# A change to a kernel

A Trainium2 kernel in raw Bass. Each change is traced through the code before it is run; then its result is given, and at the end why.

## The inputs

From the reference program:

~~~python
D_MODEL = 1024
BATCH = 1
SEQ = 512
DEPTH = 2
N_META = 16
EXPAND = 2
D_INNER = EXPAND * D_MODEL
N_A = DEPTH // 2
N_B = DEPTH - N_A
GLA_HEADS = 4
GLA_DK_TOTAL = D_INNER // 2
GLA_HEAD_K = GLA_DK_TOTAL // GLA_HEADS
GLA_HEAD_V = D_INNER // GLA_HEADS
GLA_GATE_RANK = 16
GLA_GATE_NORMALIZER = 16.0
GLA_CHUNK = 16
GLA_IN_COLS = 2 * GLA_DK_TOTAL + D_INNER + GLA_GATE_RANK + D_INNER
FOX_HEADS = 16
FOX_HEAD_DIM = D_INNER // FOX_HEADS
FOX_BLOCK = 128
FOX_IN_COLS = 2 * D_INNER
KV_COLS = 2 * D_INNER + FOX_HEADS
RMS_EPS = 1e-6
NEG_INF = -1e30
kernel_name = "gla_fox_yoco_meta_hybrid"
_drawn_inputs = setup_inputs
def setup_inputs(seed: int = 0) -> dict:
    key = jax.random.key(seed)
    ks = jax.random.split(key, 16)
    f32 = jnp.float32
    nrm = lambda k, shape, scale: jax.random.normal(k, shape, f32) * scale
    return {
        "x": nrm(ks[0], (BATCH, SEQ, D_MODEL), 1.0),
        "meta_tokens": nrm(ks[1], (N_META, D_MODEL), 1.0),
        "norm_g": 1.0 + nrm(ks[2], (DEPTH, D_MODEL), 0.02),
        "gla_w_in": nrm(ks[3], (N_A, D_MODEL, GLA_IN_COLS), D_MODEL ** -0.5),
        "gla_w_gate_up": nrm(ks[4], (N_A, GLA_GATE_RANK, GLA_DK_TOTAL), GLA_GATE_RANK ** -0.5),
        "gla_b_gate": nrm(ks[5], (N_A, GLA_DK_TOTAL), 0.02),
        "gla_head_norm_g": 1.0 + nrm(ks[6], (N_A, GLA_HEAD_V), 0.02),
        "gla_w_out": nrm(ks[7], (N_A, D_INNER, D_MODEL), 0.5 * D_INNER ** -0.5),
        "kv_norm_g": 1.0 + nrm(ks[8], (D_MODEL,), 0.02),
        "fox_w_kv": nrm(ks[9], (D_MODEL, KV_COLS), D_MODEL ** -0.5),
        "fox_b_forget": nrm(ks[10], (FOX_HEADS,), 0.02),
        "fox_w_in": nrm(ks[11], (N_B, D_MODEL, FOX_IN_COLS), D_MODEL ** -0.5),
        "fox_w_out": nrm(ks[12], (N_B, D_INNER, D_MODEL), 0.5 * D_INNER ** -0.5),
        "final_norm_g": 1.0 + nrm(ks[13], (D_MODEL,), 0.02),
    }
def setup_inputs(seed=0):
    import zlib
    import numpy as np
    out = dict(_drawn_inputs(seed))
    spreads = {}
    factors = {'norm_g': 4.274,
     'gla_b_gate': 8.0,
     'gla_head_norm_g': 8.0,
     'kv_norm_g': 8.0,
     'fox_b_forget': 8.0,
     'final_norm_g': 2.746}
    for name, (base, spread) in spreads.items():
        noise = np.random.default_rng([zlib.crc32(name.encode()), seed]).standard_normal(out[name].shape)
        drawn = base * np.exp(spread * noise) if base else spread * noise
        out[name] = __import__('jax').numpy.asarray(drawn.astype(out[name].dtype))
    for name, factor in factors.items():
        out[name] = (out[name] * factor).astype(out[name].dtype)
    return out
~~~

## The kernel

This version passes the check below. Parts that the changes do not touch are left out, as marked.

~~~python
import concourse.bass as bass
from concourse import mybir
from contextlib import ExitStack
F32 = mybir.dt.float32
F32R = mybir.dt.float32r
I32 = mybir.dt.int32
ALU = mybir.AluOpType
ACT = mybir.ActivationFunctionType
AX = mybir.AxisListType
P = 128
D_MODEL = 1024
D_INNER = 2 * D_MODEL
META = 16
SEQ = 512
T = META + SEQ
HALF = T // 2
KT = D_MODEL // P
BLK = 128
NBLK = SEQ // BLK
# ... lines 20 to 23 left out
CT, VT = GLA_DK // P, GLA_DV // P
GLA_Q_SCALE = GLA_DK ** -0.5
GATE_NORM = 16.0
RANK = 16
FOX_HEADS = 16
FOX_Q_SCALE = (D_INNER // FOX_HEADS) ** -0.5
YT = D_INNER // P
# ... lines 31 to 46 left out
A_LAST = 1344
A_ALL = 1360
# ... lines 49 to 55 left out
AF_ALL = 1408
EXPS = ["qd", "kd", "q32", "k32", "q64", "k64", "kb", "qb", "eb", "qm", "km"]
DIFS = ["32", "64", "128", "end"]
MULS = ["qd", "q32", "q64", "qj3", "qj2", "qj1", "qj0", "qc2", "qc1", "qc0", "qm", "kd", "k32", "k64", "kb", "km"]
ROOTS = ["x", "h0", "h1", "h2", "h3", "x2", "first", "second"]
HS = SEQ // 2
WARM = 12
R_HI, R_MID, R_LO, R_ALL = 0, 32, 64, 64 + META
ROOT_AT, CUM_AT = 272, 432
# ... lines 65 to 71 stand in the diff
    more = [f"k{h + 1}", f"q{h + 1}"] if h + 1 < FOX_HEADS else []
    jobs = [f"r{h}"] + more[:1] + more[1:] + [f"a{h}"] + ([f"x{h + 1}"] if more else [])
    return jobs + ([f"v{h + 2}"] if h + 2 < FOX_HEADS else [])
JOBS = (["LOW"] + [j for h in range(GLA_HEADS) for j in gla_jobs(h)] + [f"W{d}" for d in range(KT)]
        + ["k0", "LOWF", "q0", "v0", "x0", "v1"] + [j for h in range(FOX_HEADS) for j in fox_step(h)] + [f"w{d}" for d in range(KT)])
JOB = {j: n for n, j in enumerate(JOBS)}
PLACE, BEFORE = {}, {}
_slots = 0
for _job in JOBS:
    if _job[0] == "A" or _job in ("G00", "G01"):
# ... lines 82 to 84 left out
    elif _job[0] in "XG" or _job in ("LOW", "K00", "LOWF"):
# ... lines 86 to 98 left out
def two(ap):
    return ap.rearrange("p (h n) -> p h n", h=2)
def program(nc, xT, consts, vecs, w_low, w_up, w_all, w_f, out):
    with ExitStack() as c:
        def sb(name, shape, dt=F32, on=c):
            return on.enter_context(nc.sbuf_tensor(name, shape, dt))
        def sem(name):
            return c.enter_context(nc.semaphore(name))
        psum = c.enter_context(nc.psum_tensor("psum", [P, 8 * BANK], F32))
        cst = sb("cst", [P, C_ALL])
        vec = sb("vec", [P, V_ALL])
# ... lines 110 to 114 left out
        y_lo = sb("y_lo", [P, YT, T], F32R)
# ... lines 116 to 119 left out
        rstd = sb("rstd", [P, T])
        rtok = sb("rtok", [P, NBLK + 1])
        f_raw = sb("f_raw", [P, KT, RANK])
        f_w = sb("f_w", [P, KT, 48], F32R)
        zeros = sb("zeros", [P, P])
        with ExitStack() as one:
# ... lines 126 to 130 left out
            s1 = sb("s1", [P, CT, T], F32, one)
            s2 = sb("s2", [P, CT, T], F32, one)
# ... lines 133 to 144 left out
            gv_hi = sb("gv_hi", [P, NBLK + 1, P], F32R, one)
            gv_lo = sb("gv_lo", [P, NBLK + 1, P], F32R, one)
            gsr = sb("gsr", [P, 2, T], F32, one)
            with ExitStack() as two_:
                g_hi = sb("g_hi", [P, A_ALL], F32R, two_)
                g_lo = sb("g_lo", [P, A_ALL], F32R, two_)
            with ExitStack() as two_:
                low_raw = sb("low_raw", [P, KT, RANK], F32, two_)
# ... lines 153 to 181 left out
        glow, glow_b = y[0:RANK, 11, :], y[0:RANK, 8, :]
        up = y[0:RANK, 9:11, :].rearrange("p a n -> p (a n)")[:, 0:D_INNER // 2]
        g_stack = y_lo[0:R_ALL, 12, :]
        up_stack = y_lo[0:R_ALL, 13:15, :].rearrange("p a n -> p (a n)")[:, 0:D_INNER // 2]
# ... lines 186 to 189 left out
        z_lo = y_lo[:, :, 0:SEQ]
# ... lines 191 to 197 left out
        def halves(b, rows=P):
            return psum[0:rows, b * BANK:(b + 2) * BANK].rearrange("p (h n) -> p h n", h=2)[:, :, 0:HALF]
        def slot(job):
            return PLACE[job]
        def joined(b):
            return psum[:, (b + 1) * BANK - BLK:(b + 1) * BANK + T - BLK]
        sums = nc.dram_tensor("sums", (FOX_HEADS, T), F32, kind="Internal").ap()
        x_loaded = [sem(f"x_loaded{k}") for k in range(KT)]
        w_loaded = [sem(f"w_loaded{n}") for n in range(LO_RING)]
        ones_loaded = sem("ones_loaded")
        first_loaded, first_hi, first_lo = (sem(n) for n in ("first_loaded", "first_hi", "first_lo"))
        vec_loaded, low_loaded, cst_loaded, up_loaded, f_loaded, stored = (
            sem(n) for n in ("vec_loaded", "low_loaded", "cst_loaded", "up_loaded", "f_loaded", "stored"))
        hi_made, lo_made = sem("hi_made"), sem("lo_made")
        job_done, half_done, sums_done, score_done, rtok_done, prob_done = (
# ... lines 213 to 224 stand in the diff
        fsq_made, facc_made = sem("fsq_made"), sem("facc_made")
        f_copied, f_sum, f_logit, f_abs, f_exp, f_ln, f_min, f_log, f_cum, cum_done, cum_made, sums_kept, sub_loaded, sub_made, pads = (
            sem(n) for n in ("f_copied", "f_sum", "f_logit", "f_abs", "f_exp", "f_ln", "f_min", "f_log", "f_cum", "cum_done",
                             "cum_made", "sums_kept", "sub_loaded", "sub_made", "pads"))
        kf_made, khi_made, klo_made, qf_made, qhi_made, qlo_made, biased = (
            sem(n) for n in ("kf_made", "khi_made", "klo_made", "qf_made", "qhi_made", "qlo_made", "biased"))
        fvt_made, fvhi_made, fvlo_made, fr_made, fsilu_made = (
            sem(n) for n in ("fvt_made", "fvhi_made", "fvlo_made", "fr_made", "fsilu_made"))
        max_made, prob_made, inv_made, prob_scaled, ahi_made, alo_made, fy_made, zhi_made, zlo_made = (
            sem(n) for n in ("max_made", "prob_made", "inv_made", "prob_scaled", "ahi_made", "alo_made", "fy_made", "zhi_made", "zlo_made"))
        o_made, osq_made, oacc_made, scaled, final_made, tail_done = (
            sem(n) for n in ("o_made", "osq_made", "oacc_made", "scaled", "final_made", "tail_done"))
        def wait_slot(pe, job):
            b = BEFORE[job]
            if b is None:
                return
            kind = b[0]
            if b == "LOW":
                pe.wait_ge(glow_summed, 1)
            elif b == "LOWF":
                pe.wait_ge(f_sum, 1)
# ... lines 246 to 253 stand in the diff
                    pe.wait_ge(k_made, 2 * h + n + 1)
                elif kind == "V":
                    pe.wait_ge(vt_made, 4 * h + n + 1)
                elif kind == "R":
                    pe.wait_ge(r_made, 4 * h + n + 1)
                elif kind == "X":
                    pe.wait_ge(vlo_made, 4 * h + n + 1)
                else:
# ... lines 262 to 288 left out
        def done(eng, job):
            eng.wait_ge(job_done, JOB[job] + 1)
        block = c.enter_context(nc.Block())
        @block.sync
        def _(sp):
            def load(n):
                if n >= LO_RING:
                    wait_chunk_used(sp, n - LO_RING)
                sp.dma_start(raw[:, n % LO_RING, :], w_all[n]).then_inc(w_loaded[n % LO_RING], 16)
            sp.dma_start(vec[:], vecs).then_inc(vec_loaded, 16)
            sp.dma_start(low_raw[:], w_low).then_inc(low_loaded, 16)
            for k in range(KT):
                sp.dma_start(hT[:, k, :], xT[:, k, :]).then_inc(x_loaded[k], 16)
                if k == 0:
                    sp.dma_start(raw[:, 0, 0:CH // 2], w_all[0, :, 0:CH // 2]).then_inc(first_loaded, 16)
# ... lines 304 to 314 stand in the diff
                    sp.wait_ge(biased, NBLK * h)
                else:
                    sp.wait_ge(f_cum, 1)
                    sp.dma_start(sums, fb).then_inc(sums_kept, 16)
                    sp.wait_ge(sums_kept, 16)
                for b in range(NBLK):
                    n = KEYS[b]
                    sp.dma_start(sub[:, SUB_AT[b]:SUB_AT[b] + n], sums[h:h + 1, 0:n].to_broadcast([P, n])).then_inc(sub_loaded, 16)
# ... lines 323 to 325 left out
                if n in spread:
                    spread_sums(spread[n])
                load(n)
            for half in range(2):
                c0 = half * HS
                for d in range(0, KT, 2):
                    sp.wait_ge(final_made, half * KT + d + 2)
                    sp.dma_start(out[:, d:d + 2, c0:c0 + HS], hT[:, d:d + 2, META + c0:META + c0 + HS]).then_inc(stored, 16)
# ... lines 334 to 339 stand in the diff
                for b in range(NBLK):
                    diag = sub[:, SUB_AT[b] + KEYS[b] - BLK:SUB_AT[b] + KEYS[b]]
                    nc.gpsimd.tensor_tensor(diag, diag, above, ALU.add).then_inc(sub_made, 1)
        @block.scalar
        def _(act):
            def split(n):
                if n >= len(CHUNKS):
                    return
# ... lines 348 to 350 left out
                nc.scalar.activation(w_hi[:, n % HI_RING, :], raw[:, n % LO_RING, :], ACT.Copy).then_inc(hi_made, 1)
            def ahead(name):
                split(CHUNK[name] + AHEAD)
            def root(name, n_values, half=None):
                n = ROOTS.index(name)
                act.wait_ge(sums_done, n + 1)
                if n:
                    act.wait_ge(rstd_made, n)
                dst = two(sq[:, 0, :]) if half is None else sq[:, 0, half * HS:half * HS + HS]
                src = halves(4) if half is None else bank(4 + half, 0, HS)
                nc.scalar.activation(dst, src, ACT.Sqrt, scale=1.0 / n_values, bias=eps[:]).then_inc(rooted, 1)
            act.wait_ge(vec_loaded, 16)
            act.wait_ge(low_loaded, 16)
            act.wait_ge(zeroed, 2)
            nc.scalar.activation(rtok[:, 0:1], eps[:], ACT.Sqrt)
            act.wait_ge(zeroed, 3)
            nc.scalar.activation(low_w[:, :, 0:RANK], low_raw[:], ACT.Copy).then_inc(low_hi, 1)
            for k in range(KT):
                act.wait_ge(x_loaded[k], 16)
                nc.scalar.activation(xh[:, k, :], hT[:, k, :], ACT.Copy, scale=vec[:, G_NORM0 + k:G_NORM0 + k + 1]).then_inc(xh_made, 1)
                if k == 0:
                    act.wait_ge(first_loaded, 16)
                    nc.scalar.activation(w_hi[:, 0, 0:CH // 2], raw[:, 0, 0:CH // 2], ACT.Copy).then_inc(first_hi, 1)
                if k == 2:
                    act.wait_ge(w_loaded[0], 16)
                    nc.scalar.activation(w_hi[:, 0, CH // 2:CH], raw[:, 0, CH // 2:CH], ACT.Copy).then_inc(hi_made, 1)
            split(1)
            for k in range(KT):
                if k >= 2:
                    act.wait_ge(added, max(1, k - 2))
                nc.scalar.activation(sq[:, k % 2, :], hT[:, k, :], ACT.Square).then_inc(squared, 1)
            done(act, "LOW")
            nc.scalar.activation(two(glow_b), psum[32:32 + RANK, slot("LOW") * BANK:(slot("LOW") + 2) * BANK].rearrange("p (h n) -> p h n", h=2)[:, :, 0:HALF],
# ... lines 384 to 403 stand in the diff
                act.wait_ge(g_exp, h + 1)
                nc.scalar.activation(s1[:], s1[:], ACT.Ln, bias=1.0).then_inc(g_ln, 1)
            def dif(h, name):
                act.wait_ge(dif_made, h * len(DIFS) + DIFS.index(name) + 1)
            def gla_value(h, v):
                done(act, f"V{h}{v}")
                if 4 * h + v >= 2:
                    done(act, f"X{h}{v - 2}" if v >= 2 else f"X{h - 1}{v + 2}")
                nc.scalar.activation(two(gvt2[v % 2]), halves(slot(f"V{h}{v}")), ACT.Copy).then_inc(vt_made, 1)
            def decays(h):
# ... lines 414 to 416 left out
                nc.scalar.activation(qd[:], s1[:, :, 0:SEQ], ACT.Exp, scale=1 / GATE_NORM).then_inc(exp_made, 1)
                nc.scalar.activation(kd[:], s1[:, :, 0:SEQ], ACT.Exp, scale=-1 / GATE_NORM).then_inc(exp_made, 1)
                dif(h, "64")
                v = s2[:, :, 0:SEQ].rearrange("p t (a h n) -> p t a h n", h=2, n=32)
                nc.scalar.activation(q32[:, 0], v[:, 0, :, 1, :], ACT.Exp, scale=1 / GATE_NORM)
                nc.scalar.activation(q32[:, 1], v[:, 1, :, 1, :], ACT.Exp, scale=1 / GATE_NORM).then_inc(exp_made, 1)
                nc.scalar.activation(k32[:, 0], v[:, 0, :, 0, :], ACT.Exp, scale=-1 / GATE_NORM)
                nc.scalar.activation(k32[:, 1], v[:, 1, :, 0, :], ACT.Exp, scale=-1 / GATE_NORM).then_inc(exp_made, 1)
# ... lines 425 to 427 left out
                v = s1[:, :, 0:SEQ].rearrange("p t (a h n) -> p t a h n", h=2, n=64)
                nc.scalar.activation(q64[:, 0], v[:, 0, :, 1, :], ACT.Exp, scale=1 / GATE_NORM)
                nc.scalar.activation(q64[:, 1], v[:, 1, :, 1, :], ACT.Exp, scale=1 / GATE_NORM).then_inc(exp_made, 1)
                nc.scalar.activation(k64[:, 0], v[:, 0, :, 0, :], ACT.Exp, scale=-1 / GATE_NORM)
                nc.scalar.activation(k64[:, 1], v[:, 1, :, 0, :], ACT.Exp, scale=-1 / GATE_NORM).then_inc(exp_made, 1)
                dif(h, "end")
                nc.scalar.activation(kb[:], s2[:, :, 0:SEQ], ACT.Exp, scale=-1 / GATE_NORM).then_inc(exp_made, 1)
                act.wait_ge(exp_made, h * len(EXPS) + EXPS.index("k64") + 1)
                nc.scalar.activation(s1[:, :, BLK:T], b_[:, :, BLK:T], ACT.Exp, scale=1 / GATE_NORM).then_inc(exp_made, 1)
                nc.scalar.activation(eb[:], b_[:, :, BLK - 1:SEQ:BLK], ACT.Exp, scale=1 / GATE_NORM).then_inc(exp_made, 1)
                nc.scalar.activation(qm[:], b_[:, :, SEQ:T], ACT.Exp, scale=1 / GATE_NORM).then_inc(exp_made, 1)
                nc.scalar.activation(km[:], b_[:, :, SEQ:T], ACT.Exp, scale=-1 / GATE_NORM).then_inc(exp_made, 1)
            def gla_values_hi(h, v):
                n = 4 * h + v
                x = slot(f"X{h}{v}")
                done(act, f"X{h}{v}")
                act.wait_ge(rtok_made, 2)
                if n:
                    done(act, f"A{h}{v - 1}" if v else f"A{h - 1}3")
                if n == 0:
                    act.wait_ge(stack_zeroed, 1)
                for r in (R_HI, R_MID):
                    nc.scalar.activation(gv_hi[r:r + META, NBLK, :], bank(x, 0, P, 0, META), ACT.Copy, scale=rtok[0:META, NBLK:NBLK + 1])
                for b in range(NBLK):
                    i = nc.scalar.activation(gv_hi[:, b, :], bank(x + 1, b * P, (b + 1) * P), ACT.Copy, scale=rtok[:, b:b + 1])
# ... lines 453 to 456 left out
            def gla_square(h, v):
                done(act, f"A{h}{v}")
                if v >= 2:
                    act.wait_ge(hacc_made, 3 * h + v - 1)
                elif h:
                    act.wait_ge(hacc_made, 3 * h)
                    act.wait_ge(rstd_made, h + 1)
                else:
                    act.wait_ge(rstd_made, 1)
                nc.scalar.activation(sq[:, v % 2, :], joined(slot(f"A{h}{v}")), ACT.Square).then_inc(hsq_made, 1)
            def gla_scores_hi(h):
                act.wait_ge(score_done, h + 1)
                if h:
                    done(act, f"A{h - 1}3")
                nc.scalar.activation(g_hi[:, 0:400], bank(4, 0, 400), ACT.Copy).then_inc(ghi_made, 1)
                act.wait_ge(masked, 3 * h + 1)
                nc.scalar.activation(g_hi[:, 400:800], bank(5, 0, 400), ACT.Copy).then_inc(ghi_made, 1)
                act.wait_ge(masked, 3 * h + 2)
                nc.scalar.activation(g_hi[:, 800:1200], bank(6, 0, 400), ACT.Copy).then_inc(ghi_made, 1)
                act.wait_ge(masked, 3 * h + 3)
                nc.scalar.activation(g_hi[:, 1200:1344], bank(7, 0, 144), ACT.Copy).then_inc(ghi_made, 1)
                if h == 0:
                    act.wait_ge(stack_zeroed, 2)
                nc.scalar.activation(g_hi[R_LO:R_ALL, A_LAST:A_ALL], bank(7, 144, 160, 0, META), ACT.Copy)
                nc.scalar.activation(g_hi[R_HI:META, A_LAST:A_ALL], bank(7, 144, 160, 0, META), ACT.Copy).then_inc(ghi_made, 1)
            def y_high(h):
                act.wait_ge(yn_made, 2 * h + 2)
                act.wait_ge(score_done, GLA_HEADS)
                for i in range(4 * h, 4 * h + 4):
                    nc.scalar.activation(y_hi[:, i, :], y[:, i, :], ACT.Copy).then_inc(yhi_made, 1)
            for h in range(GLA_HEADS):
# ... lines 488 to 495 left out
                else:
# ... lines 497 to 502 left out
                    if h == 1:
                        act.wait_ge(f_loaded, 16)
                        act.wait_ge(zeroed, 4)
                        nc.scalar.activation(f_w[:, :, 0:RANK], f_raw[:], ACT.Copy).then_inc(f_hi_made, 1)
# ... lines 507 to 545 left out
            for d in range(KT):
# ... lines 547 to 551 left out
                if d == 0:
                    act.wait_ge(rstd_made, 5)
                nc.scalar.activation(sq[:, d % 2, :], hT[:, d, :], ACT.Square).then_inc(fsq_made, 1)
                nc.scalar.activation(zh[:, d, :], hT[:, d, :], ACT.Copy, scale=vec[:, G_KV + d:G_KV + d + 1]).then_inc(zh_made, 1)
                if d:
                    ahead(f"W{d}b")
                nc.scalar.activation(x2h[:, d, :], hT[:, d, META:T], ACT.Copy, scale=vec[:, G_NORM1 + d:G_NORM1 + d + 1]).then_inc(x2h_made, 1)
            root("x2", D_MODEL)
            H = FOX_HEADS
            def keys_hi(h):
# ... lines 562 to 564 left out
                nc.scalar.activation(fk_hi[:], fkf[:], ACT.Copy).then_inc(khi_made, 1)
            def queries_hi(h):
# ... lines 567 to 569 left out
                nc.scalar.activation(fq_hi[:], fkf[:, 0:SEQ], ACT.Copy).then_inc(qhi_made, 1)
            def fox_value(h):
# ... lines 572 to 576 left out
                nc.scalar.activation(two(fvt), halves(slot(f"v{h}")), ACT.Copy).then_inc(fvt_made, 1)
            def fox_values_hi(h):
# ... lines 579 to 583 left out
                if h == 0:
                    act.wait_ge(stack_zeroed, 3)
# ... lines 586 to 590 left out
            def softmax(h):
                for b in range(NBLK):
# ... lines 593 to 596 left out
                    nc.scalar.activation(v, v, ACT.Exp, scale=-1.0, bias=top[:, b:b + 1], accum_out=tot[:, b:b + 1]).then_inc(prob_made, 1)
# ... lines 598 to 600 left out
            def probs_hi(h):
# ... lines 602 to 604 left out
                nc.scalar.activation(a_hi[:, 0:512], bank(4), ACT.Copy).then_inc(ahi_made, 1)
                nc.scalar.activation(a_hi[:, 512:928], bank(5, 0, 416), ACT.Copy).then_inc(ahi_made, 1)
                if h == 0:
                    act.wait_ge(stack_zeroed, 4)
                nc.scalar.activation(a_hi[R_LO:R_ALL, 1376:1408], bank(5, 416, 448, 0, META), ACT.Copy)
                nc.scalar.activation(a_hi[R_HI:META, 1376:1408], bank(5, 416, 448, 0, META), ACT.Copy).then_inc(ahi_made, 1)
                nc.scalar.activation(a_hi[:, 928:1376], bank(6, 0, 448), ACT.Copy).then_inc(ahi_made, 1)
            def z_high(n0, n1):
                for i in range(n0, n1):
                    act.wait_ge(fy_made, i + 1)
                    nc.scalar.activation(z_hi[:, i, :], y[:, i, 0:SEQ], ACT.Copy).then_inc(zhi_made, 1)
            done(act, "LOWF")
            x = slot("LOWF")
            nc.scalar.activation(two(f_a), psum[32:32 + H, x * BANK:(x + 2) * BANK].rearrange("p (h n) -> p h n", h=2)[:, :, 0:HALF],
                                 ACT.Copy).then_inc(f_copied, 1)
            ahead("k0")
            act.wait_ge(f_logit, 1)
            nc.scalar.activation(f_t, fb, ACT.Abs, bias=vec[0:H, B_F:B_F + 1]).then_inc(f_abs, 1)
# ... lines 623 to 626 left out
            nc.scalar.activation(f_t, f_t, ACT.Ln, bias=1.0).then_inc(f_ln, 1)
# ... lines 628 to 634 left out
            for h in range(H):
# ... lines 636 to 650 left out
                if h == H - 2:
                    done(act, f"k{H - 1}")
# ... lines 653 to 666 left out
            for d in range(KT - 1):
# ... lines 668 to 672 left out
                if d == 0:
                    act.wait_ge(rstd_made, 6)
                nc.scalar.activation(sq[:, d % 2, 0:SEQ], hT[:, d, META:T], ACT.Square).then_inc(osq_made, 1)
                nc.scalar.activation(hT[:, d, META:T], hT[:, d, META:T], ACT.Copy, scale=vec[:, G_FIN + d:G_FIN + d + 1]).then_inc(scaled, 1)
# ... lines 677 to 682 left out
            for half, name in enumerate(ROOTS[-2:]):
# ... lines 684 to 686 left out
                nc.scalar.activation(hT[:, d, cols], hT[:, d, cols], ACT.Copy, scale=vec[:, G_FIN + d:G_FIN + d + 1]).then_inc(scaled, 1)
                root(name, D_MODEL, half)
        @block.vector
        def _(dve):
            def split(n):
# ... lines 692 to 694 left out
                nc.vector.tensor_tensor(w_lo[:, n % LO_RING, :], raw[:, n % LO_RING, :], w_hi[:, n % HI_RING, :].bitcast(F32),
                                        ALU.subtract).then_inc(lo_made, 1)
            def ahead(name):
                split(CHUNK[name] + AHEAD)
            def tt(out, a, b, op, made):
                nc.vector.tensor_tensor(out, a, b, op).then_inc(made, 1)
            def inverse(name, dst):
                n = ROOTS.index(name)
                dve.wait_ge(rooted, n + 1)
                nc.vector.reciprocal(dst, sq[:, 0, :]).then_inc(rstd_made, 1)
            nc.vector.memset(zeros[:], 0.0).then_inc(zeroed, 1)
# ... lines 706 to 712 stand in the diff
            for k in range(KT):
                dve.wait_ge(xh_made, k + 1)
                nc.vector.scalar_tensor_tensor(xl[:, k, :], hT[:, k, :], vec[:, G_NORM0 + k:G_NORM0 + k + 1], xh[:, k, :].bitcast(F32),
                                               op0=ALU.mult, op1=ALU.subtract).then_inc(xl_made, 1)
                if k == 0:
                    dve.wait_ge(first_hi, 1)
                    tt(w_lo[:, 0, 0:CH // 2], raw[:, 0, 0:CH // 2], w_hi[:, 0, 0:CH // 2].bitcast(F32), ALU.subtract, first_lo)
                if k == 2:
                    dve.wait_ge(hi_made, 1)
                    tt(w_lo[:, 0, CH // 2:CH], raw[:, 0, CH // 2:CH], w_hi[:, 0, CH // 2:CH].bitcast(F32), ALU.subtract, lo_made)
            split(1)
            for k in range(1, KT):
                dve.wait_ge(squared, k + 1)
                if k == 1:
                    tt(acc[:], sq[:, 0, :], sq[:, 1, :], ALU.add, added)
# ... lines 728 to 753 stand in the diff
                tt(s2[:], s2[:], s1[:], ALU.subtract, g_log)
                dve.wait_ge(g_log, h + 1)
                for t in range(CT):
                    nc.vector.tensor_tensor_scan(b_[:, t, :], reset, s2[:, t, :], 0.0, ALU.mult, ALU.add).then_inc(g_cum, 1)
            def minus_at(out, width, mid):
                v = b_[:, :, 0:SEQ].rearrange("p t (a n) -> p t a n", n=width)
                ref = v[:, :, :, mid:mid + 1].to_broadcast([P, CT, SEQ // width, width])
                tt(out[:, :, 0:SEQ].rearrange("p t (a n) -> p t a n", n=width), v, ref, ALU.subtract, dif_made)
            def exped(h, name):
                dve.wait_ge(exp_made, h * len(EXPS) + EXPS.index(name) + 1)
            def decays(h):
                dve.wait_ge(g_cum, 2 * h + 2)
                if h:
                    gla_key(h, 0)
                minus_at(s1, 32, 15)
                minus_at(s2, 64, 31)
# ... lines 770 to 772 left out
                minus_at(s1, 128, 63)
                exped(h, "k32")
                minus_at(s2, 128, 127)
            def muls_q(h):
                dve.wait_ge(q_made, 2 * h + 2)
                exped(h, "qd")
                tt(qd[:], qd[:], q[:, :, 0:SEQ], ALU.mult, mul_made)
                exped(h, "q32")
                v = q[:, :, 0:SEQ].rearrange("p t (a h n) -> p t a h n", h=2, n=32)
                nc.vector.tensor_tensor(q32[:, 0], q32[:, 0], v[:, 0, :, 1, :], ALU.mult)
                tt(q32[:, 1], q32[:, 1], v[:, 1, :, 1, :], ALU.mult, mul_made)
                exped(h, "q64")
                v = q[:, :, 0:SEQ].rearrange("p t (a h n) -> p t a h n", h=2, n=64)
                nc.vector.tensor_tensor(q64[:, 0], q64[:, 0], v[:, 0, :, 1, :], ALU.mult)
                tt(q64[:, 1], q64[:, 1], v[:, 1, :, 1, :], ALU.mult, mul_made)
# ... lines 788 to 790 left out
                for j in (3, 2, 1, 0):
                    t0, w = span(j + 1)
                    tt(qj[:, :, QJ_AT[j]:QJ_AT[j] + w], s1[:, :, t0:t0 + w], q[:, :, t0:t0 + w], ALU.mult, mul_made)
                for j in (2, 1, 0):
                    w = OFF_W[j + 1]
                    before = MULS.index("qj3" if j == 2 else f"qc{j + 1}")
                    dve.wait_ge(mul_made, h * len(MULS) + max(before, MULS.index(f"qj{j + 1}")) + 1)
                    tt(qj[:, :, QJ_AT[j] + BLK:QJ_AT[j] + BLK + w], qj[:, :, QJ_AT[j + 1]:QJ_AT[j + 1] + w],
                       eb[:, :, j + 1:j + 2].to_broadcast([P, CT, w]), ALU.mult, mul_made)
                exped(h, "qm")
                tt(qm[:], qm[:], q[:, :, SEQ:T], ALU.mult, mul_made)
            def muls_k(h):
                dve.wait_ge(k_made, 2 * h + 2)
                exped(h, "km")
                tt(kd[:], kd[:], k_[:, :, 0:SEQ], ALU.mult, mul_made)
                v = k_[:, :, 0:SEQ].rearrange("p t (a h n) -> p t a h n", h=2, n=32)
                nc.vector.tensor_tensor(k32[:, 0], k32[:, 0], v[:, 0, :, 0, :], ALU.mult)
                tt(k32[:, 1], k32[:, 1], v[:, 1, :, 0, :], ALU.mult, mul_made)
                v = k_[:, :, 0:SEQ].rearrange("p t (a h n) -> p t a h n", h=2, n=64)
                nc.vector.tensor_tensor(k64[:, 0], k64[:, 0], v[:, 0, :, 0, :], ALU.mult)
                tt(k64[:, 1], k64[:, 1], v[:, 1, :, 0, :], ALU.mult, mul_made)
                tt(kb[:], kb[:], k_[:, :, 0:SEQ], ALU.mult, mul_made)
                tt(km[:], km[:], k_[:, :, SEQ:T], ALU.mult, mul_made)
            def gla_query(h, t):
                done(dve, f"Q{h}{t}")
                nc.vector.scalar_tensor_tensor(two(q[:, t, :]), halves(slot(f"Q{h}{t}")), GLA_Q_SCALE, two(rstd[:]),
                                               op0=ALU.mult, op1=ALU.mult).then_inc(q_made, 1)
            def gla_key(h, t):
                done(dve, f"K{h}{t}")
                tt(two(k_[:, t, :]), halves(slot(f"K{h}{t}")), two(rstd[:]), ALU.mult, k_made)
            def gla_gate(h, v):
                done(dve, f"R{h}{v}")
# ... lines 823 to 825 left out
                tt(two(gsr[:, v % 2, :]), halves(slot(f"R{h}{v}")), two(rstd[:]), ALU.mult, r_made)
            def gla_values_lo(h, v):
                x = slot(f"X{h}{v}")
                dve.wait_ge(vhi_made, 4 * h + v + 1)
                nc.vector.scalar_tensor_tensor(gv_hi[R_LO:R_ALL, NBLK, :], bank(x, 0, P, 0, META), rtok[0:META, NBLK:NBLK + 1],
                                               gv_hi[0:META, NBLK, :].bitcast(F32), op0=ALU.mult, op1=ALU.subtract)
                for b in range(NBLK):
                    i = nc.vector.scalar_tensor_tensor(gv_lo[:, b, :], bank(x + 1, b * P, (b + 1) * P), rtok[:, b:b + 1],
                                                       gv_hi[:, b, :].bitcast(F32), op0=ALU.mult, op1=ALU.subtract)
# ... lines 835 to 842 left out
            def gla_scores_lo(h):
                if h:
                    done(dve, f"A{h - 1}3")
                for n, (src, c0, c1, rows) in enumerate(((bank(4, 0, 400), 0, 400, P), (bank(5, 0, 400), 400, 800, P),
                                                         (bank(6, 0, 400), 800, 1200, P), (bank(7, 0, 144), 1200, 1344, P),
                                                         (bank(7, 144, 160, 0, META), A_LAST, A_ALL, META))):
                    dve.wait_ge(ghi_made, 5 * h + max(n + 1, 5 if n == 3 else 0))
                    lo = g_lo[:, c0:c1] if rows == P else g_hi[R_MID:R_MID + META, c0:c1]
                    tt(lo, src, g_hi[0:rows, c0:c1].bitcast(F32), ALU.subtract, glo_made)
            def gla_out(h, v):
# ... lines 853 to 855 left out
                nc.vector.scalar_tensor_tensor(y[:, n, :], joined(slot(f"A{h}{v}")), vec[:, G_HEAD + v:G_HEAD + v + 1], gsr[:, v % 2, :],
                                               op0=ALU.mult, op1=ALU.mult).then_inc(y_made, 1)
                if v == 1:
                    dve.wait_ge(sums_done, h + 1)
                    tt(acc[:], sq[:, 0, :], sq[:, 1, :], ALU.add, hacc_made)
                elif v > 1:
                    dve.wait_ge(hacc_made, 3 * h + v - 1)
                    tt(acc[:], acc[:], sq[:, v % 2, :], ALU.add, hacc_made)
            def head_norm(h):
                inverse(f"h{h}", acc[:])
                dve.wait_ge(rstd_made, h + 2)
                dve.wait_ge(y_made, 4 * h + 4)
                for i in (4 * h, 4 * h + 2):
                    tt(y[:, i:i + 2, :], y[:, i:i + 2, :], acc[:].rearrange("p (a n) -> p a n", a=1).to_broadcast([P, 2, T]), ALU.mult, yn_made)
            def y_low(h):
                for i in range(4 * h, 4 * h + 4):
                    dve.wait_ge(yhi_made, i + 1)
# ... lines 873 to 894 stand in the diff
                gate_sums(h)
                if h:
                    ahead(f"K{h}0")
                decays(h)
                if h:
                    ahead(f"K{h}1")
                muls_q(h)
                ahead(f"V{h}0")
# ... lines 903 to 939 left out
            dve.wait_ge(f_hi_made, 1)
            tt(f_w[:, :, 32:48], f_raw[:], f_w[:, :, 0:RANK].bitcast(F32), ALU.subtract, f_lo_made)
            for d in range(KT):
                if d:
                    ahead(f"W{d}a")
                done(dve, f"W{d}")
                tt(two(hT[:, d, :]), halves(slot(f"W{d}")), two(hT[:, d, :]), ALU.add, h_made)
                dve.wait_ge(fsq_made, d + 1)
                if d == 1:
                    dve.wait_ge(sums_done, 5)
                    tt(acc[:], sq[:, 0, :], sq[:, 1, :], ALU.add, facc_made)
                elif d > 1:
                    dve.wait_ge(facc_made, d - 1)
                    tt(acc[:], acc[:], sq[:, d % 2, :], ALU.add, facc_made)
                dve.wait_ge(zh_made, d + 1)
                dve.wait_ge(h_made, d + 1)
                nc.vector.scalar_tensor_tensor(zl[:, d, :], hT[:, d, :], vec[:, G_KV + d:G_KV + d + 1], zh[:, d, :].bitcast(F32),
                                               op0=ALU.mult, op1=ALU.subtract).then_inc(zl_made, 1)
# ... lines 958 to 960 left out
                nc.vector.scalar_tensor_tensor(x2l[:, d, :], hT[:, d, META:T], vec[:, G_NORM1 + d:G_NORM1 + d + 1], x2h[:, d, :].bitcast(F32),
                                               op0=ALU.mult, op1=ALU.subtract).then_inc(x2l_made, 1)
            H = FOX_HEADS
            nc.vector.memset(fv_hi[0:R_ALL, NBLK, :].bitcast(F32), 0.0).then_inc(stack_zeroed, 1)
            nc.vector.memset(a_hi[0:R_ALL, AF_AT[NBLK]:AF_ALL].bitcast(F32), 0.0).then_inc(stack_zeroed, 1)
            inverse("x2", rstd[:])
# ... lines 967 to 976 left out
            def fox_query(h):
# ... lines 978 to 980 left out
                nc.vector.scalar_tensor_tensor(fkf[:, 0:SEQ], bank(slot(f"q{h}")), FOX_Q_SCALE, rstd[:, META:T],
                                               op0=ALU.mult, op1=ALU.mult).then_inc(qf_made, 1)
# ... lines 983 to 997 left out
            def subtract_sums(h, b):
# ... lines 999 to 1006 left out
                nc.vector.scalar_tensor_tensor(o, off, cum_t[:, b, h:h + 1], scores(b), op0=ALU.subtract, op1=ALU.subtract).then_inc(biased, 1)
# ... lines 1008 to 1021 left out
            def scale_probs(h):
                for b in range(NBLK):
# ... lines 1024 to 1030 left out
                    nc.vector.tensor_scalar(v, v, inv[:, b:b + 1], None, ALU.mult).then_inc(prob_scaled, 1)
# ... lines 1032 to 1052 left out
            dve.wait_ge(rstd_made, 6)
# ... lines 1054 to 1062 left out
            nc.vector.tensor_scalar(fb, fb, vec[0:H, B_F:B_F + 1], 0.0, ALU.add, ALU.min).then_inc(f_min, 1)
# ... lines 1064 to 1070 left out
            nc.vector.tensor_tensor_scan(fb, ones[0:H, 0:1].to_broadcast([H, T]), f_t, 0.0, ALU.mult, ALU.add).then_inc(f_cum, 1)
# ... lines 1072 to 1140 left out
            def last_inverse(half):
                n = ROOTS.index("first") + half
                dve.wait_ge(rooted, n + 1)
                cols = slice(half * HS, half * HS + HS)
                nc.vector.reciprocal(rstd[:, cols], sq[:, 0, cols]).then_inc(rstd_made, 1)
                dve.wait_ge(rstd_made, n + 1)
# ... lines 1147 to 1162 left out
        def _(pe):
# ... lines 1164 to 1179 left out
            def strip(job, x, before=None):
                w = weights(job)
                wait_slot(pe, job)
                project(whole(job), w, x, range(KT), 0, KT - 1, before).then_inc(job_done, 1)
            def strip_late(job, x):
                w = weights(job)
                wait_slot(pe, job)
                project([(bank(slot(job)), 0, SEQ)], w, x, range(KT), 0, KT - 1).then_inc(job_done, 1)
# ... lines 1188 to 1211 left out
            x1 = (xh[:], xl[:])
            def gate_logits(h, t):
# ... lines 1214 to 1216 left out
                for n in range(2):
                    i = nc.tensor.matmul(halves(slot(job))[:, n, :], up_stack[:, c0:c0 + P], g_stack[:, n * HALF:(n + 1) * HALF], start=True, stop=True)
                i.then_inc(job_done, 1)
            def gla_scores(h):
                pe.wait_ge(mul_made, (h + 1) * len(MULS))
                pe.wait_ge(rooted, h + 1)
# ... lines 1223 to 1254 left out
            def gla_attend(h, v):
# ... lines 1256 to 1259 left out
                x = slot(job)
                vs, gs = (gv_hi, gv_lo), (g_hi, g_lo)
# ... lines 1262 to 1269 left out
                nc.tensor.matmul(bank(x + 1, 384, 400), gv_hi[0:R_ALL, NBLK, :], g_hi[0:R_ALL, A_LAST:A_ALL], start=False, stop=True).then_inc(job_done, 1)
            pe.wait_ge(zeroed, 1)
            for n in range(WARM):
                nc.tensor.matmul(bank(2, 0, P), zeros[:], zeros[:], start=True, stop=True)
            pe.wait_ge(low_lo, 1)
            w = [m[:, 0, :].rearrange("p (k n) -> p k n", n=P) for m in (w_hi, w_lo)]
            for k in range(KT):
                pe.wait_ge(xl_made, k + 1)
                i = low_rank("LOW", low_w[:], x1, k)
# ... lines 1279 to 1281 left out
                    pe.wait_ge(first_lo, 1)
                if k == KT // 2:
                    pe.wait_ge(lo_made, 1)
                i = project(whole("Q00"), w, x1, range(k, k + 1), 0, KT - 1)
            i.then_inc(job_done, 1)
            def sum_input(k):
                if k == KT - 1:
                    pe.wait_ge(ones_loaded, 16)
# ... lines 1290 to 1304 stand in the diff
                transposed(f"X{h}{v}", gvt2[v % 2])
            for h in range(GLA_HEADS):
                if h:
                    strip(f"Q{h}0", x1)
                    gate_logits(h, 1)
                    pe.wait_ge(hacc_made, 3 * h)
# ... lines 1311 to 1325 stand in the diff
                strip(f"V{h}1", x1)
                strip(f"R{h}1", x1)
                gla_scores(h)
                strip(f"V{h}2", x1)
                gla_attend(h, 0)
                gla_transposed(h, 1)
                strip(f"R{h}2", x1)
                gla_attend(h, 1)
                gla_transposed(h, 2)
                strip(f"V{h}3", x1)
                gla_attend(h, 2)
                gla_transposed(h, 3)
                strip(f"R{h}3", x1)
# ... lines 1339 to 1341 left out
            ys = (y_hi[:], y_lo[:])
# ... lines 1343 to 1369 left out
            pe.wait_ge(f_lo_made, 1)
# ... lines 1371 to 1376 left out
            strip("v0", xk)
            pe.wait_ge(rstd_made, 6)
# ... lines 1379 to 1390 left out
            strip("v1", xk, sums_by_token)
# ... lines 1392 to 1486 left out
def kernel(x, meta_tokens, norm_g, gla_w_in, gla_w_gate_up, gla_b_gate, gla_head_norm_g, gla_w_out, kv_norm_g,
# ... lines 1488 to 1495 left out
    def strip(w, c0, n=P):
        return w[:, c0:c0 + n].reshape(KT, P, n).transpose(1, 0, 2).reshape(P, KT * n)
# ... lines 1498 to 1516 left out
    vec = np.zeros((P, V_ALL), np.float32)
# ... lines 1518 to 1549 left out
~~~

## The check

Each version is built for the chip and then run in the instruction-level simulator with its race detector on. The run must end, and the outputs must be finite and agree with the reference within bounds. A version can fail by a data race, a semaphore race, a deadlock, NaN or inf, wrong values, a read of memory that it has not written, or a refusal by the build. The simulator fills memory that was never written with NaN and refuses most reads of bytes that still belong to an earlier tile. The race detector takes semaphore waits and drains, with what follows from them, as order. Queue order serves between TensorE's matmuls and transposes, except in the row-tile case below; on another engine it does not order a compute instruction's write after an earlier compute instruction's read, whatever the distance. It also counts as data races, when nothing orders them, two engines on one PSUM bank and 32-partition quadrant, reads included; two matmuls from different row tiles of one tiling mode into one bank and quadrant; and two Pool instructions in which different Q7 cores both read or both write the same 16 partitions, the cores being counted from each operand's start partition. A wait on an engine's compute instruction covers its earlier compute instructions. Most reads of SBUF or PSUM bytes last written under another tensor's name are refused, padding included.

## Change 1, to the kernel above

~~~diff
--- before.py
+++ after.py
@@ -65,7 +65,7 @@
 def gla_strips(h):
     return [f"Q{h}0", f"Q{h}1", f"K{h}0", f"K{h}1", f"V{h}0", f"R{h}0", f"V{h}1", f"R{h}1", f"V{h}2", f"R{h}2", f"V{h}3", f"R{h}3"]
 def gla_jobs(h):
-    first = ["Q00", "Q01", "G00", "K00", "G01"] if h == 0 else [f"Q{h}0", f"G{h}1", f"Q{h}1", f"K{h}0"]
+    first = ["Q00", "Q01", "K00", "G00", "G01"] if h == 0 else [f"Q{h}0", f"G{h}1", f"Q{h}1", f"K{h}0"]
     return (first + [f"K{h}1", f"V{h}0", f"R{h}0", f"X{h}0", f"V{h}1", f"R{h}1", f"V{h}2", f"A{h}0", f"X{h}1", f"R{h}2",
                      f"A{h}1", f"X{h}2", f"V{h}3", f"A{h}2", f"X{h}3", f"R{h}3", f"A{h}3"] + ([f"G{h + 1}0"] if h + 1 < GLA_HEADS else []))
 def fox_step(h):
@@ -213,12 +213,12 @@
             sem(n) for n in ("job_done", "half_done", "sums_done", "score_done", "rtok_done", "prob_done"))
         xh_made, xl_made, squared, added, rooted, rstd_made, rtok_made = (
             sem(n) for n in ("xh_made", "xl_made", "squared", "added", "rooted", "rstd_made", "rtok_made"))
-        low_hi, low_lo, f_hi_made, f_lo_made, zeroed, stack_zeroed, g_stack_zeroed, glow_copied, glow_summed, glow_made, glow_hi, glow_lo, up_hi, up_lo = (
-            sem(n) for n in ("low_hi", "low_lo", "f_hi_made", "f_lo_made", "zeroed", "stack_zeroed", "g_stack_zeroed", "glow_copied", "glow_summed", "glow_made", "glow_hi", "glow_lo", "up_hi", "up_lo"))
+        low_hi, low_lo, f_hi_made, f_lo_made, zeroed, stack_zeroed, g_stack_zeroed, glow_copied, glow_summed, glow_hi, glow_lo, up_hi, up_lo = (
+            sem(n) for n in ("low_hi", "low_lo", "f_hi_made", "f_lo_made", "zeroed", "stack_zeroed", "g_stack_zeroed", "glow_copied", "glow_summed", "glow_hi", "glow_lo", "up_hi", "up_lo"))
         q_made, k_made, vt_made, r_made, silu_made, vhi_made, vlo_made = (
             sem(n) for n in ("q_made", "k_made", "vt_made", "r_made", "silu_made", "vhi_made", "vlo_made"))
-        g_abs, g_exp, g_ln, g_min, g_log, g_cum, dif_made, exp_made, mul_made = (
-            sem(n) for n in ("g_abs", "g_exp", "g_ln", "g_min", "g_log", "g_cum", "dif_made", "exp_made", "mul_made"))
+        g_read, g_abs, g_exp, g_ln, g_min, g_log, g_cum, dif_made, exp_made, mul_made = (
+            sem(n) for n in ("g_read", "g_abs", "g_exp", "g_ln", "g_min", "g_log", "g_cum", "dif_made", "exp_made", "mul_made"))
         masked, ghi_made, glo_made, hsq_made, hacc_made, y_made, yn_made, yhi_made, ylo_made = (
             sem(n) for n in ("masked", "ghi_made", "glo_made", "hsq_made", "hacc_made", "y_made", "yn_made", "yhi_made", "ylo_made"))
         h_made, zh_made, zl_made, x2h_made, x2l_made = (sem(n) for n in ("h_made", "zh_made", "zl_made", "x2h_made", "x2l_made"))
@@ -246,8 +246,7 @@
             elif kind in "GQKVRXA":
                 h, n = int(b[1]), int(b[2])
                 if kind == "G":
-                    pe.wait_ge(g_abs, 2 * h + n + 1)
-                    pe.wait_ge(g_min, 2 * h + n + 1)
+                    pe.wait_ge(g_read, 2 * h + n + 1)
                 elif kind == "Q":
                     pe.wait_ge(q_made, 2 * h + n + 1)
                 elif kind == "K":
@@ -304,11 +303,11 @@
                 if k == 2:
                     sp.dma_start(raw[:, 0, CH // 2:CH], w_all[0, :, CH // 2:CH]).then_inc(w_loaded[0], 16)
             load(1)
+            sp.dma_start(up, w_up).then_inc(up_loaded, 16)
             sp.dma_start(ones, consts[:, C_ONES:C_ALL]).then_inc(ones_loaded, 16)
             load(2)
             sp.dma_start(cst[:, 0:C_ONES], consts[:, 0:C_ONES]).then_inc(cst_loaded, 16)
             load(3)
-            sp.dma_start(up, w_up).then_inc(up_loaded, 16)
             sp.dma_start(f_raw[:], w_f).then_inc(f_loaded, 16)
             def spread_sums(h):
                 if h:
@@ -334,6 +333,13 @@
             sp.wait_ge(stored, 16 * KT)
         @block.gpsimd
         def _(pool):
+            nc.gpsimd.memset(y_lo[0:R_ALL, 12:15, :].bitcast(F32), 0.0).then_inc(g_stack_zeroed, 1)
+            pool.wait_ge(up_loaded, 16)
+            pool.wait_ge(g_stack_zeroed, 1)
+            for r in (R_HI, R_MID):
+                nc.gpsimd.tensor_copy(up_stack[r:r + RANK, :], up).then_inc(up_hi, 1)
+            pool.wait_ge(up_hi, 1)
+            nc.gpsimd.tensor_tensor(up_stack[R_LO:R_LO + RANK, :], up, up_stack[R_HI:R_HI + RANK, :].bitcast(F32), ALU.subtract).then_inc(up_lo, 1)
             pool.wait_ge(cst_loaded, 16)
             for h in range(FOX_HEADS):
                 pool.wait_ge(sub_loaded, 16 * NBLK * (h + 1))
@@ -384,20 +390,17 @@
                                  ACT.Copy).then_inc(glow_copied, 1)
             split(2)
             act.wait_ge(zeroed, 2)
-            act.wait_ge(up_loaded, 16)
+            root("x", D_MODEL)
+            act.wait_ge(glow_summed, 1)
             act.wait_ge(g_stack_zeroed, 1)
-            for r in (R_HI, R_MID):
-                nc.scalar.activation(up_stack[r:r + RANK, :], up, ACT.Copy).then_inc(up_hi, 1)
-            root("x", D_MODEL)
-            act.wait_ge(glow_made, 1)
             for r in (R_HI, R_LO):
                 nc.scalar.activation(g_stack[r:r + RANK, :], glow, ACT.Copy).then_inc(glow_hi, 1)
             def gate_abs(h, t):
-                done(act, f"G{h}{t}")
+                act.wait_ge(g_read, 2 * h + t + 1)
                 if h:
                     act.wait_ge(mul_made, (h - 1) * len(MULS) + MULS.index("qj0") + 1)
                 col = B_GATE + h * CT + t
-                nc.scalar.activation(two(s1[:, t, :]), halves(slot(f"G{h}{t}")), ACT.Abs, bias=vec[:, col:col + 1]).then_inc(g_abs, 1)
+                nc.scalar.activation(s1[:, t, :], s2[:, t, :], ACT.Abs, bias=vec[:, col:col + 1]).then_inc(g_abs, 1)
             def gate_log(h):
                 act.wait_ge(g_abs, 2 * h + 2)
                 nc.scalar.activation(s1[:], s1[:], ACT.Exp, scale=-1.0).then_inc(g_exp, 1)
@@ -706,7 +709,6 @@
             nc.vector.memset(eps[:], EPS).then_inc(zeroed, 1)
             nc.vector.memset(low_w[:].rearrange("p k n -> p (k n)").bitcast(F32), 0.0).then_inc(zeroed, 1)
             nc.vector.memset(f_w[:].rearrange("p k n -> p (k n)").bitcast(F32), 0.0).then_inc(zeroed, 1)
-            nc.vector.memset(y_lo[0:R_ALL, 12:15, :].bitcast(F32), 0.0).then_inc(g_stack_zeroed, 1)
             dve.wait_ge(low_hi, 1)
             tt(low_w[:, :, 32:48], low_raw[:], low_w[:, :, 0:RANK].bitcast(F32), ALU.subtract, low_lo)
             dve.wait_ge(vec_loaded, 16)
@@ -728,26 +730,21 @@
                 else:
                     dve.wait_ge(added, k - 1)
                     tt(acc[:], acc[:], sq[:, k % 2, :], ALU.add, added)
+            dve.wait_ge(glow_copied, 1)
+            tt(two(glow), halves(slot("LOW"), RANK), two(glow_b), ALU.add, glow_summed)
             split(2)
-            nc.vector.memset(gv_hi[0:R_ALL, NBLK, :].bitcast(F32), 0.0).then_inc(stack_zeroed, 1)
-            dve.wait_ge(glow_copied, 1)
-            nc.vector.memset(g_hi[0:R_ALL, A_LAST:A_ALL].bitcast(F32), 0.0).then_inc(stack_zeroed, 1)
-            tt(two(glow), halves(slot("LOW"), RANK), two(glow_b), ALU.add, glow_summed)
-            dve.wait_ge(up_hi, 1)
-            tt(up_stack[R_LO:R_LO + RANK, :], up, up_stack[R_HI:R_HI + RANK, :].bitcast(F32), ALU.subtract, up_lo)
             inverse("x", rstd[:])
-            dve.wait_ge(rstd_made, 1)
-            dve.wait_ge(glow_summed, 1)
-            tt(glow, glow, rstd[0:RANK, :], ALU.mult, glow_made)
-            dve.wait_ge(glow_made, 1)
-            dve.wait_ge(glow_hi, 1)
-            tt(g_stack[R_MID:R_MID + RANK, :], glow, g_stack[R_HI:R_HI + RANK, :].bitcast(F32), ALU.subtract, glow_lo)
+            def gate_read(h, t):
+                done(dve, f"G{h}{t}")
+                if h:
+                    dve.wait_ge(exp_made, h * len(EXPS))
+                else:
+                    dve.wait_ge(rstd_made, 1)
+                tt(two(s2[:, t, :]), halves(slot(f"G{h}{t}")), two(rstd[:]), ALU.mult, g_read)
             def gate_min(h, t):
                 dve.wait_ge(g_abs, 2 * h + t + 1)
-                if h:
-                    dve.wait_ge(exp_made, h * len(EXPS))
                 col = B_GATE + h * CT + t
-                nc.vector.tensor_scalar(two(s2[:, t, :]), halves(slot(f"G{h}{t}")), vec[:, col:col + 1], 0.0, ALU.add, ALU.min).then_inc(g_min, 1)
+                nc.vector.tensor_scalar(s2[:, t, :], s2[:, t, :], vec[:, col:col + 1], 0.0, ALU.add, ALU.min).then_inc(g_min, 1)
             def gate_sums(h):
                 dve.wait_ge(g_ln, h + 1)
                 dve.wait_ge(g_min, 2 * h + 2)
@@ -873,22 +870,31 @@
                     tt(y_lo[:, i, :], y[:, i, :], y_hi[:, i, :].bitcast(F32), ALU.subtract, ylo_made)
             for h in range(GLA_HEADS):
                 if h == 0:
+                    gla_query(0, 0)
+                    dve.wait_ge(glow_hi, 1)
+                    dve.wait_ge(glow_summed, 1)
+                    tt(g_stack[R_MID:R_MID + RANK, :], glow, g_stack[R_HI:R_HI + RANK, :].bitcast(F32), ALU.subtract, glow_lo)
                     ahead("Q00")
-                    gla_query(0, 0)
+                    gate_read(0, 0)
+                    gla_query(0, 1)
+                    gate_read(0, 1)
                     ahead("Q01")
-                    gla_query(0, 1)
                     gate_min(0, 0)
                     gla_key(0, 0)
                     ahead("K00")
                     gate_min(0, 1)
+                    nc.vector.memset(gv_hi[0:R_ALL, NBLK, :].bitcast(F32), 0.0).then_inc(stack_zeroed, 1)
+                    nc.vector.memset(g_hi[0:R_ALL, A_LAST:A_ALL].bitcast(F32), 0.0).then_inc(stack_zeroed, 1)
                     dve.wait_ge(cst_loaded, 16)
                     gla_key(0, 1)
                 else:
+                    gate_read(h, 0)
+                    ahead(f"Q{h}0")
                     gate_min(h, 0)
-                    ahead(f"Q{h}0")
                     gla_query(h, 0)
+                    gate_read(h, 1)
+                    ahead(f"Q{h}1")
                     gate_min(h, 1)
-                    ahead(f"Q{h}1")
                     gla_query(h, 1)
                 if h == 0:
                     ahead("K01")
@@ -1290,15 +1296,15 @@
                     pe.wait_ge(added, KT - 1)
                     sum_squares("x")
             strip("Q01", x1, sum_input)
-            def first_gate(k):
-                if k == 7:
+            def first_gates(k):
+                if k == 1:
                     pe.wait_ge(glow_hi, 2)
                     pe.wait_ge(glow_lo, 1)
                     pe.wait_ge(up_hi, 2)
                     pe.wait_ge(up_lo, 1)
+                    pe.wait_ge(rooted, 1)
                     gate_logits(0, 0)
-            def second_gate(k):
-                if k == 2:
+                if k == 4:
                     gate_logits(0, 1)
             def gla_transposed(h, v):
                 pe.wait_ge(vt_made, 4 * h + v + 1)
@@ -1311,15 +1317,14 @@
                     pe.wait_ge(glo_made, 5 * h)
                     sum_squares(f"h{h - 1}")
                     strip(f"Q{h}1", x1)
-                strip(f"K{h}0", x1, None if h else first_gate)
-                strip(f"K{h}1", x1, None if h else second_gate)
+                strip(f"K{h}0", x1)
+                strip(f"K{h}1", x1, None if h else first_gates)
                 strip(f"V{h}0", x1)
                 if h == 0:
                     pe.wait_ge(cst_loaded, 16)
                     pe.wait_ge(k_made, 1)
                     pe.wait_ge(rstd_made, 1)
-                    pe.wait_ge(g_abs, 2)
-                    pe.wait_ge(g_min, 2)
+                    pe.wait_ge(g_read, 2)
                     rstd_by_token()
                 strip(f"R{h}0", x1)
                 gla_transposed(h, 0)
~~~

### Trace

1. Hunks in order.
 - `gla_jobs`: K00 moves before G00 in JOBS (JOB numbers, PLACE/BEFORE).
 - Semaphores: `glow_made` removed, `g_read` added.
 - `wait_slot`, kind G: `g_read` replaces `g_abs` plus `g_min`.
 - SP: `up` load moved earlier.
 - Pool: memset of `y_lo[0:R_ALL, 12:15]`, two copies into `up_stack`, one subtract.
 - ScalarE: `up_stack` copies gone; waits `glow_summed` instead of `glow_made`; `gate_abs` reads `s2`, not PSUM.
 - VectorE set-up: the memset, `up_stack` subtract and `glow` scaling go, along with waits on `rstd_made`, `glow_summed`, `glow_made` and `glow_hi`; `gate_read` is new; `gate_min` works in place on `s2`.
 - VectorE head loop reordered, `stack_zeroed` memsets moved there.
 - PE: both gates run inside K01 at k=1 and k=4, with a wait on `rooted`; the `rstd_by_token` wait uses `g_read`.

2. Job order. JOBS now starts LOW, Q00, Q01, K00, G00, G01, K01: numbers 0 to 6. PE issues `strip("Q01", x1, sum_input)`, `strip("K00", x1)`, then K01 with `first_gates`: `gate_logits(0, 0)` at k=1, `gate_logits(0, 1)` at k=4, K01 finishing last. `job_done` reaches 5 at G00, 6 at G01, 7 at K01. The numbers agree with the `done` targets. Placement tests put G00/G01 with the A jobs and K00 with X, later G, LOW; the order inside each class as printed is unchanged. The placement bodies are left out.

3. Does G00 overwrite the sums that the root reads? `root("x")` reads `halves(4)`. `pe.wait_ge(rooted, 1)` precedes the gates, so even if G00 lands in banks 4 and 5, that read is ordered. Closed for the root.

4. Semaphore names. `glow_made` leaves both the tuple and the name list, and each printed use is gone; `g_read` enters both at the front. Counts: `gate_read(h, t)` increments once per call in the order (0,0), (0,1), (1,0), ..., so `2 * h + t + 1` is 1, 2, 3 up to 8 at (3,1). The `wait_slot` target 2h+n+1 matches. One engine increments it.

5. Pool operands. `up` is `y[0:RANK, 9:11]`, SBUF; `up_stack` lies in `y_lo`, SBUF; no PSUM operand. The memset covers 80 partitions, cores 0 to 4 by start partition. The copies write partitions 0 and 32, each with core 0, so partitions 32 to 47 were written by another core; `pool.wait_ge(g_stack_zeroed, 1)` stands between. The subtract reads the R_HI rows after `up_hi` 1, the first copy, and writes 64 to 79 after the memset wait. All reads of `up` are counted from partition 0, core 0. The Trainium skill warns that consecutive Pool instructions are no barrier between cores; the printed waits answer it here. `pool.wait_ge(up_loaded, 16)` covers the DMA.

6. `g_stack` zero rows. ScalarE waits `g_stack_zeroed` 1 before writing R_HI and R_LO; VectorE writes R_MID after `glow_hi` 1, so after the memset by that chain. PE waits `glow_hi` 2, `glow_lo` 1, `up_hi` 2, `up_lo` 1. Every row of the 80 is covered.

7. `glow` itself. VectorE writes it after `glow_copied` 1. ScalarE reads it after `glow_summed`, and VectorE reads it after its own `dve.wait_ge(glow_summed, 1)`. K00, if it takes LOW's banks, has `pe.wait_ge(glow_summed, 1)`, which follows both reads of LOW. Closed.

8. Arithmetic. The matmul is linear in `glow`, and rstd varies over tokens, the free axis of the logits. `tt(two(s2[:, t, :]), halves(...), two(rstd[:]), ALU.mult, g_read)` puts the same factor after the matmul. Abs and min then add the bias. The values agree with the earlier form.

9. `s2` and `s1` hazards. `gate_abs` waits `g_read` before reading `s2`. `gate_min` waits `g_abs` 2h+t+1, which covers that read and, through it, the write by `gate_read`. For h=1, `gate_read` waits `exp_made` 11, the last exponent of head 0, so readers of the old `s2` have ended; h=3 waits 33. One PSUM source per VectorE instruction. Closed.

10. Removed waits: what now orders the first reads of `rstd`? In the earlier code `inverse("x", rstd[:])` was followed at once by `dve.wait_ge(rstd_made, 1)`. That line is gone from there. `inverse` is printed whole: `dve.wait_ge(rooted, n + 1)`, then `nc.vector.reciprocal(dst, sq[:, 0, :]).then_inc(rstd_made, 1)`, with no wait after it. `gate_read` carries `dve.wait_ge(rstd_made, 1)` for h=0, but only when it is called.

11. The h=0 branch now begins with `gla_query(0, 0)`. Its body is `done(dve, "Q00")`, that is `job_done` >= 2, then a `scalar_tensor_tensor` reading `two(rstd[:])`. Could the Q00 wait imply the reciprocal? No: Q00 finishes on PE before `sum_squares("x")` is issued in Q01, so its increment precedes `rooted`, and so the reciprocal.

12. Could another wait between them cover it? `split(2)` comes before `inverse`. Between `inverse` and the head loop come helper definitions; the parts left out there fall in or beside these definitions, and none printed waits on `rstd_made`. The `glow_hi` and `glow_summed` waits follow the query, and so does the `rstd_made` wait in `gate_read(0, 0)`. Thus the reciprocal writes `rstd` and the next VectorE instruction reads all of it with only an already met wait between.

13. Does VectorE queue order save this? The Trainium skill's VectorE page says that the DRAIN does not make a same-engine read after write safe: the reader can see stale data without a semaphore. The check accepts waits and drains as order, and grants queue order between compute instructions only on TensorE, the row-tile case apart. This pair has neither. It is a data race in SBUF on `rstd`, on every schedule.

14. Remaining places. The moved `stack_zeroed` memsets keep their order, counts 1 and 2; ScalarE waits on them before use. Progress: `gate_read(0, 0)` needs K01's weights, split by `ahead("Q00")` just before if `AHEAD` is 3; the constant and ScalarE's matching order at h=0 are left out, so a cycle is not shown. `rstd_by_token` waits `rstd_made` 1 itself.

15. Ranking. The unordered reciprocal and `gla_query(0, 0)` are certain and come early, before any gate work; a cycle in the left-out ScalarE order is only possible. The forecast is a data race on `rstd`, reported at the first head's first query.

Verdict before the run: it fails with a data race (chance of passing: 5 in 100).

### Result

The version failed with a data race.

~~~text
RaceCondition: Single-core race (core 0)
READ(rstd) without proper synchronization with prior op WRITE(rstd) which is DVE instruction #26, but this READ is only synchronized with DVE instructions through #23.
Prior Instruction I-2247 : DVE Reciprocal wait:S[rooted]>=1 out=[dt.float32@rstd_set:[[528, 128], [1, 528]]] in=[dt.float32@sq_set:[[1056, 128], [1, 528]]]  update:S[rstd_made]++1
Current Instruction I-2249 : DVE TensorScalarPtr wait:S[job_done]>=2 out=[dt.float32@q_set:[[1056, 128], [1, 528]]] in=[dt.float32@psum_set:[[4096, 128], [512, 2], [1, 264]], 0.0625, dt.float32@rstd_set:[[528, 128], [1, 528]]] op0=AluOpType.mult reverse0=False op1=AluOpType.mult reverse1=False apply_transpose=False is_tensor_scalar_addr=False is_scalar_tensor_tensor=True is_tensor_tensor_scan=False negate_second_output=False  update:S[q_made]++1
~~~

## Trying a fix

Steps 10 to 13 found this: I-2247 is the reciprocal of `inverse("x", rstd[:])`, I-2249 is `gla_query(0, 0)`, which is synchronized with VectorE only through #23, short of #26. The removed `dve.wait_ge(rstd_made, 1)` must return after `inverse`, ahead of every reader.

~~~diff
--- before.py
+++ after.py
@@ -735,4 +735,5 @@
             split(2)
             inverse("x", rstd[:])
+            dve.wait_ge(rstd_made, 1)
             def gate_read(h, t):
                 done(dve, f"G{h}{t}")
~~~

The wait orders the reciprocal before `gla_query(0, 0)` and every later VectorE read of `rstd`. It adds no cycle, since the reciprocal depends only on `rooted`, which PE's sums in Q01 feed. The remaining risk was hidden by this fault: both gates now run inside K01, so K01's slot wait must not need `q_made` 2, and ScalarE must split its chunk before `gate_abs(0, 0)`. Both rest on left-out lines and likely hold. Chance of passing: 84 in 100.

The patched version passed the check.

The pass confirms that the restored wait cures the race. The patched version was not run on a chip. The forecast's risks over K01's slot and ScalarE's split rested on left-out lines; the run ended without a deadlock. No part of the change is given up, and the `rstd_made` wait left in `gate_read` is now redundant.

## Why change 1 failed

The deciding rule is the check's: queue order alone orders no VectorE read after a write; a wait or drain must. Before the change, the wait directly after `inverse` met it for every later reader on that engine.

The rule is not the simulator's alone: the Trainium skill's VectorE page measured, on trn2, a following VectorE instruction reading the just-written tail of a tile stale without a semaphore. That reader took only the tail; the query reads all of `rstd` from its start, and whether a chip would give it stale values was not run here.

The trace in hindsight. The forecast was right, and steps 10 to 13 decided it. Step 12 says of the stretch with the helper definitions "none printed waits on `rstd_made`"; the definitions of `gate_read` and `head_norm` both hold such a wait. Neither is called before the first query, so the finding stands. Recounted and correct: `job_done` 5, 6 and 7, `g_read` up to 8, `exp_made` 11 and 33. Step 14's weight split rested on a guess, "if `AHEAD` is 3"; the patched version keeps that order and completes in the simulator, so no cycle exists there. Steps 2 and 7 leaned in part on the left-out placement bodies.

To carry over. When a change drops a wait after a VectorE write or moves it into a later helper, find the first later VectorE read or overwrite of that buffer in the new order and check that a drain, or a wait that covers the write directly or through other waits, stands between.
